# A change to a kernel

A Trainium2 kernel in Tile. Each change is traced through the code before it is run; then its result is given, and at the end why.

## The inputs

From the reference program:

~~~python
D_MODEL = 1024
BATCH = 1
SEQ = 256
DEPTH = 2
PLE_DIM = 256
HEAD_DIM = 64
DIFF_HEADS = 4
DSA_HEADS = 8
IDX_HEADS = 8
IDX_DIM = 64
TOPK_MAX = 256
N_GROUPS = 4
EXPERTS_PER_GROUP = 8
TOP_K_IN_GROUP = 2
D_EXPERT = 256
ROPE_THETA = 500000.0
ROT_DIM = HEAD_DIM // 4
Q_BLOCK = 128
LN_EPS = 1e-5
NEG_INF = -1e30
ALPHA = (2 * DEPTH) ** 0.25
BETA = (8 * DEPTH) ** -0.25
DIFF_WIDTH = DIFF_HEADS * 2 * HEAD_DIM
DSA_WIDTH = DSA_HEADS * HEAD_DIM
SPLIT_SIZES = (DIFF_WIDTH, DIFF_WIDTH, DIFF_WIDTH, DSA_WIDTH, DSA_WIDTH, DSA_WIDTH,
               IDX_HEADS * IDX_DIM, IDX_DIM, IDX_HEADS, D_MODEL, D_MODEL)
W_IN_COLS = sum(SPLIT_SIZES)
kernel_name = 'hybrid_diffattn_dsa_hiermoe_deepnorm'
_drawn_inputs = setup_inputs
def setup_inputs(seed: int = 0) -> dict:
    key = jax.random.key(seed)
    ks = jax.random.split(key, 24)
    L, D = DEPTH, D_MODEL
    G, E, F = N_GROUPS, EXPERTS_PER_GROUP, D_EXPERT
    nrm = lambda k, shape, scale: jax.random.normal(k, shape, jnp.float32) * scale
    return {
        'x': nrm(ks[0], (BATCH, SEQ, D), 1.0),
        'p': nrm(ks[1], (L, BATCH, SEQ, PLE_DIM), 1.0),
        'positions': jnp.broadcast_to(jnp.arange(SEQ, dtype=jnp.int32), (BATCH, SEQ)),
        'w_in': nrm(ks[2], (L, D, W_IN_COLS), D ** -0.5),
        'diff_lambda': nrm(ks[3], (L, 4, HEAD_DIM), 0.1),
        'diff_subln_g': 1.0 + nrm(ks[4], (L, 2 * HEAD_DIM), 0.01),
        'w_branch_diff': nrm(ks[5], (L, DIFF_WIDTH, D), DIFF_WIDTH ** -0.5),
        'w_branch_dsa': nrm(ks[6], (L, DSA_WIDTH, D), DSA_WIDTH ** -0.5),
        'w_out': nrm(ks[7], (L, D, D), BETA * D ** -0.5),
        'ln1_g': 1.0 + nrm(ks[8], (L, D), 0.01),
        'ln1_b': nrm(ks[9], (L, D), 0.01),
        'w_route_group': nrm(ks[10], (L, D, G), D ** -0.5),
        'b_route_group': nrm(ks[11], (L, G), 0.01),
        'w_route_expert': nrm(ks[12], (L, D, G * E), D ** -0.5),
        'b_route_expert': nrm(ks[13], (L, G * E), 0.01),
        'w_exp_gate': nrm(ks[14], (L, G, E, D, F), D ** -0.5),
        'w_exp_up': nrm(ks[15], (L, G, E, D, F), D ** -0.5),
        'w_exp_down': nrm(ks[16], (L, G, E, F, D), BETA * F ** -0.5),
        'w_ple': nrm(ks[17], (L, PLE_DIM, D), BETA * PLE_DIM ** -0.5),
        'w_ple_gate': nrm(ks[18], (L, D, D), D ** -0.5),
        'ln2_g': 1.0 + nrm(ks[19], (L, D), 0.01),
        'ln2_b': nrm(ks[20], (L, D), 0.01),
    }
def setup_inputs(seed=0):
    import zlib
    import numpy as np
    out = dict(_drawn_inputs(seed))
    spreads = {}
    factors = {'diff_lambda': 3.643,
     'diff_subln_g': 8.0,
     'ln1_g': 3.157,
     'ln1_b': 2.774,
     'b_route_group': 5.384,
     'b_route_expert': 6.103,
     'ln2_g': 3.479,
     'ln2_b': 3.238}
    for name, (base, spread) in spreads.items():
        noise = np.random.default_rng([zlib.crc32(name.encode()), seed]).standard_normal(out[name].shape)
        drawn = base * np.exp(spread * noise) if base else spread * noise
        out[name] = __import__('jax').numpy.asarray(drawn.astype(out[name].dtype))
    for name, factor in factors.items():
        out[name] = (out[name] * factor).astype(out[name].dtype)
    return out
~~~

## The kernel

This version passes the check below. Parts that the changes do not touch are left out, as marked.

~~~python
import math
from contextlib import ExitStack
import numpy as np
import concourse.bass as bass
import concourse.tile as tile
from concourse import mybir
from concourse.bass import ds
from concourse._compat import with_exitstack
F32 = mybir.dt.float32
F32R = mybir.dt.float32r
BF16 = mybir.dt.bfloat16
F16 = mybir.dt.float16
I32 = mybir.dt.int32
AF = mybir.ActivationFunctionType
OP = mybir.AluOpType
AX = mybir.AxisListType
PSUM = bass.MemoryType.PSUM
D = 1024
S = 256
DEPTH = 2
P = 128
KT = D // P
TT = S // P
HD = 64
ROT = 16
HALF = 8
THETA = 500000.0
TOPK = 64
NG, EPG = 4, 8
NE = NG * EPG
FE = 256
PLE = 256
EPS = 1e-5
NEG = -1e30
GONE = -3e38
TAKEN = -3.2e38
ALPHA = (2 * DEPTH) ** 0.25
FAR = 1000.0
NFIX = 6
NBIG = 12
SEC = ["iq", "sq", "sk", "sv", "dq", "dk", "dv", "ga0", "ga1", "gb0", "gb1"]
N_IN = 4 * len(SEC)
O_BR = N_IN
O_OUT = O_BR + 8
O_PLE = O_OUT + 8
O_PLG = O_PLE + 2
O_EXP = O_PLG + 8
N_SLOT = O_EXP + 6 * NE
class Arena:
    def __init__(self, n):
        self.n, self.clock, self.low = n, 0, n
        self.free_at = {b: b - n for b in range(n)}
    def take(self, load, young):
        assert self.free_at, "the arena is full"
        order = sorted(self.free_at, key=self.free_at.get)
        b = order[0] if load else order[max(0, len(order) - 1 - young)]
        del self.free_at[b]
        self.low = min(self.low, len(self.free_at))
        return b
    def give(self, b):
        self.clock += 1
        assert b not in self.free_at
        self.free_at[b] = self.clock
@with_exitstack
def tile_hybrid_trunk(ctx: ExitStack, tc: tile.TileContext, x_in, xT_in, pT_in, pos_in, ws, wik, wrt, lnv,
                      brt, lamv, sublnv, out, places=47, t2b=4, young=4, gsb=1, hTb=1, silb=2, nring=5, early=(4, 5, 6), nahead=4, apart=8, npre=36, wA=1, wB=1, wC=1, wD=1, wE=3, inorder=2, e0=3, e1=3,  nearly_=0, peng_=1, ifat=10, im=0, df=0, dh=15, nol=0, diag=1, rpool='0000', lastemb=1, lastat=6, pre_if=(4,5), npair=2, fh=False, fg=0, order=(0,1,10,2,3,4,5,6,7,8,9), engs=None, nemb=1, nwarm=9, nfine=2, nah=4, o1=False, o2=False, o3=True, o4=True, order2=True, pa=2, pb=7, f1=True):
    nc = tc.nc
    V, A, G = nc.vector, nc.scalar, nc.gpsimd
    class Tensor:
        last = None
        def matmul(self, *a, **k):
            self.last = nc.tensor.matmul(*a, **k)
        def transpose(self, *a, **k):
            self.last = nc.tensor.transpose(*a, **k)
    PE = Tensor()
    def behind(*instructions):
        c = ExitStack()
        for i in instructions:
            if i is not None:
                c.enter_context(tc.issue_after(i.ins))
        return c
    def in_turn():
        return tc.issue_after(PE.last.ins)
    cp = ctx.enter_context(tc.tile_pool(name="cp", bufs=1))
    wk = ctx.enter_context(tc.tile_pool(name="wk", bufs=2))
    ps = ctx.enter_context(tc.tile_pool(name="ps", bufs=4, space=PSUM))
    cnt = [0]
    def nm(s):
        cnt[0] += 1
        return f"{s}_{cnt[0]}"
    def acc():
        return ps.tile([P, 512], F32, tag="acc", bufs=4, name=nm("acc"))
    def bank():
        return ps.tile([P, 512], F32, tag="mm", bufs=4, name=nm("mm"))
    def wt(shape, dt, tag, bufs):
        return wk.tile(shape, dt, tag=tag, bufs=bufs, name=nm(tag))
    arena = Arena(places)
    class Held:
        def __init__(self, shape, dt=F32, load=False, place=None):
            self.b = arena.take(load, young) if place is None else place
            self.t = wk.tile([P, 1024], dt, tag=f"a{self.b}", bufs=1, name=nm("a"))
            if len(shape) == 2:
                names = "a b"
                self.v = self.t[:, :shape[0] * shape[1]].rearrange("p (a b) -> p a b", a=shape[0])
            else:
                self.v = self.t[:, :shape[0]]
        def free(self):
            arena.give(self.b)
    class Gathered:
        def __init__(self, held=True):
            self.h = Held([KT, P]) if held else None
            self.half = [self.h.v[:, 4 * i:4 * i + 4, :] if held else t2([P, 4, P]) for i in range(2)]
        def free(self):
            if self.h:
                self.h.free()
    def free(*hs):
        for h in hs:
            h.free()
    def load(l, i, shape):
        r = Held(shape, load=True)
        nc.sync.dma_start(r.t, ws[l, i])
        return r
    class Split:
        def __init__(self, nb):
            self.hi = [Held([4, S], F32R) for _ in range(nb // 4)]
            self.lo = [Held([4, S], F32R) for _ in range(nb // 4)]
        def get(self, k, t):
            ts = slice(t * P, (t + 1) * P)
            return self.hi[k // 4].v[:, k % 4, ts], self.lo[k // 4].v[:, k % 4, ts]
        def put(self, q, t, src):
            ts = slice(t * P, (t + 1) * P)
            split(self.hi[q].v[:, :, ts], self.lo[q].v[:, :, ts], src)
        def free(self):
            free(*self.hi, *self.lo)
    def t2(shape, dt=F32):
        return wt(shape, dt, "t2", t2b)
    def cuts(shape):
        t, at = t2(shape), [0]
        def cut(*shape, rows=P):
            n = math.prod(shape)
            c = t[:rows, at[0]:at[0] + n]
            at[0] += n
            assert at[0] <= 512
            names = "abc"[:len(shape)]
            return c.rearrange(f"p ({' '.join(names)}) -> p {' '.join(names)}", **dict(zip(names, shape)))
        return cut
    def bcast_load(src, offset, n, t):
        nc.sync.dma_start(t, bass.AP(tensor=src.tensor, offset=src.offset + offset, ap=[[0, P], [1, n]]))
    copied = [None, None]
    def split(hi, lo, src, eng=V):
        copied[0] = A.activation(hi, src, AF.Copy)
        copied[1] = eng.tensor_tensor(lo, src, hi, op=OP.subtract)
    if nwarm:
        z = t2([P, 512], BF16)
        V.memset(z, 0.0)
        b = bank()
        for _ in range(nwarm):
            PE.matmul(b, z[:, :P], z, start=True, stop=True)
        A.activation(wt([P, TT, 1], F32, "rs", 1)[:, 0], z[:, :1], AF.Sin)
    xT = Split(KT)
    ahead, ready = [], []
    nearly, peng = nearly_, peng_
    x0 = [Held([4, S]) for _ in range(2)]
    for k in range(0, KT, 2):
        w = Held([2, 512], load=True)
        ahead.append(w)
        step = 1 if k < nfine else 2
        for i in range(0, 2, step):
            c = slice(k % 4 + i, k % 4 + i + step)
            xv = x0[k // 4].v[:, c, :]
            nc.sync.dma_start(xv, xT_in[:, k + i:k + i + step, :])
            nc.sync.dma_start(w.t[:, i * 512:(i + step) * 512], ws[0, k // 2, :, i * 512:(i + step) * 512])
            split(xT.hi[k // 4].v[:, c, :], xT.lo[k // 4].v[:, c, :], xv)
    free(*x0)
    x = None
    identr = cp.tile([P, P], F32R, name="identr")
    ident = identr.bitcast(F32)
    identb = cp.tile([P, P], BF16, name="identb")
    trib = cp.tile([P, P], BF16, name="trib")
    onesb = cp.tile([P, P], BF16, name="onesb")
    cmb = cp.tile([P, S], BF16, name="cmb")
    iom = cp.tile([P, P], F16, name="iom")
    kbon = cp.tile([P, NE], F32, name="kbon")
    few = cp.tile([P, 8], F32, name="few")
    kid, mhalf, nlams = few[:, 0:2], few[:, 2:6], few[:, 6:6 + DEPTH]
    cs = cp.tile([P, TT, HALF], F32, name="cs")
    sn = cp.tile([P, TT, HALF], F32, name="sn")
    def causal(t):
        return cmb[:, P * (TT - 1 - t):]
    def constants():
        cut = cuts([P, 512])
        posi = wt([P, TT], I32, "rs", 1)
        A.dma_start(posi, pos_in)
        jp = t2([P, S], I32)
        G.iota(jp, pattern=[[1, S]], base=0, channel_multiplier=-1)
        jpf = t2([P, S])
        V.tensor_copy(jpf, jp)
        V.tensor_scalar(identr, jpf[:, :P], 0.0, None, op0=OP.is_equal)
# ... lines 199 to 201 left out
        V.tensor_scalar(cmb, jpf, float(P), NEG, op0=OP.is_gt, op1=OP.mult)
        G.iota(iom, pattern=[[1, P]], base=-int(FAR), channel_multiplier=0, allow_small_or_imprecise_dtypes=True)
        G.iota(kbon, pattern=[[-1, NE]], base=NE - 1, channel_multiplier=0, allow_small_or_imprecise_dtypes=True)
        V.tensor_scalar(kbon[:, :NFIX], kbon[:, :NFIX], 1.0e6, None, op0=OP.add)
        G.iota(kid[:, 0:1], pattern=[[0, 1]], base=0, channel_multiplier=1, allow_small_or_imprecise_dtypes=True)
        V.tensor_scalar(kid[:, 1:2], kid[:, 0:1], float(NFIX), 1.0e6, op0=OP.is_lt, op1=OP.mult)
        V.tensor_tensor(kid[:, 1:2], kid[:, 1:2], kid[:, 0:1], op=OP.subtract)
# ... lines 209 to 229 left out
        PIF = 3.14159250259
        V.tensor_scalar(ang, ang, PIF, -PIF, op0=OP.min, op1=OP.max)
        with tc.issue_after(copied[0].ins):
            A.activation(sn, ang, AF.Sin)
        V.tensor_scalar(kk, ang, -1.0, None, op0=OP.mult)
        V.tensor_tensor(ang, ang, kk, op=OP.max)
        V.tensor_scalar(ang, ang, -1.0, float(math.pi / 2), op0=OP.mult, op1=OP.add)
        with tc.issue_after(copied[0].ins):
            A.activation(cs, ang, AF.Sin)
    def factors(lv):
        cut = cuts([P, 512])
        lp, le = cut(DEPTH, 2, HD), cut(DEPTH, 2)
        lvv = lv.v.rearrange("p (l a b d) -> p l a b d", l=DEPTH, a=2, b=2)
        for l in range(DEPTH):
            V.tensor_tensor(lp[:, l], lvv[:, l, :, 0, :], lvv[:, l, :, 1, :], op=OP.mult)
        lv.free()
        V.tensor_reduce(le, lp, axis=AX.X, op=OP.add)
        A.activation(le, le, AF.Exp)
        V.tensor_tensor(nlams, le[:, :, 1], le[:, :, 0], op=OP.subtract)
        for l in range(DEPTH):
            V.tensor_scalar(nlams[:, l:l + 1], nlams[:, l:l + 1], -(0.8 - 0.6 * math.exp(-0.3 * l)), None, op0=OP.add)
    def mm3(o, xs, wh, wl, start, stop):
        PE.matmul(o, xs[0], wh, start=start, stop=False)
        PE.matmul(o, xs[0], wl, start=False, stop=False)
        PE.matmul(o, xs[1], wh, start=False, stop=stop)
    def parts(w, ring=None, eng=V, old=False):
        if ring:
            ring.append(ring.pop(0))
        r = Held([2, 512], F32R, load=old, place=ring[-1] if ring else None)
        split(r.v[:, 0, :], r.v[:, 1, :], w, eng)
        return r
    def proj(l, first, nk, xs, apart=0, ahead=(), ready=()):
        o = [acc() for _ in range(TT)]
        late = []
        def mm(t, kt, w):
            mm3(o[t], xs.get(kt, t), w.v[:, 0, :], w.v[:, 1, :], kt == 0, kt == nk - 1)
# ... lines 266 to 286 left out
    def small_T(o, xs, kt, wh, wl):
        hi, lo = xs.hi[kt // 4].v[:, kt % 4, :], xs.lo[kt // 4].v[:, kt % 4, :]
        PE.matmul(o, wh, hi, start=kt == 0, stop=False)
        PE.matmul(o, wl, hi, start=False, stop=False)
        PE.matmul(o, wh, lo, start=False, stop=kt == KT - 1)
    def transpose4(src, xs, q, t):
        b = bank()
        for j in range(4):
            PE.transpose(b[:, j * P:(j + 1) * P], src[:, j * P:(j + 1) * P], ident)
        xs.put(q, t, b.rearrange("p (j q) -> p j q", j=4))
    def wide(i, l):
        r = Held([D])
        nc.sync.dma_start(r.v[0:1], lnv[l, i:i + 1])
        G.partition_broadcast(r.v, r.v[0:1])
        return r
    def halves(x):
        return [[x[t].v[:, h * 512:(h + 1) * 512] for h in range(2)] for t in range(TT)]
    class Norm:
        def __init__(self, z, y, g, b, done, resid=None):
            self.z, self.y, self.g, self.b, self.done, self.resid = z, y, g, b, done, resid
            self.st = wt([P, TT, 2, 6], F32, "st", 1)
            self.mv = wt([P, TT, 2], F32, "mv", 1)
            self.rs = wt([P, TT, 1], F32, "rs", 1)
        def stats(self, t):
            for h in range(2):
                if self.resid:
                    self.resid(t, h)
                V.bn_stats(self.st[:, t, h, :], self.z[t][h])
            V.bn_aggr(self.mv[:, t, :], self.st[:, t])
            V.tensor_scalar(self.rs[:, t], self.mv[:, t, 1:2], EPS, None, op0=OP.add)
            return G.tensor_tensor(self.rs[:, t], self.rs[:, t], mhalf[:, :1], op=OP.pow)
        def apply(self, t, ordered=False):
            i = None
            for h in range(2):
                c = slice(h * 512, (h + 1) * 512)
                y = self.y[t].v[:, c]
                with behind(i if ordered else None):
                    V.scalar_tensor_tensor(y, self.z[t][h], self.mv[:, t, 0:1], self.g[:, c], op0=OP.subtract, op1=OP.mult)
                i = V.scalar_tensor_tensor(y, y, self.rs[:, t], self.b[:, c], op0=OP.mult, op1=OP.add)
                self.done(t, h)
            return i
    def rope(q, nh, E):
        cb = cs[:, :, None, :].to_broadcast([P, TT, nh, HALF])
        sb = sn[:, :, None, :].to_broadcast([P, TT, nh, HALF])
        qa, qb = q[:, :, :, 0:HALF], q[:, :, :, HALF:ROT]
        r = t2([P, 4, TT, 8, HALF])
        E.tensor_tensor(r[:, 0, :, :nh], qa, cb, op=OP.mult)
        E.tensor_tensor(r[:, 1, :, :nh], qb, sb, op=OP.mult)
        E.tensor_tensor(r[:, 2, :, :nh], qb, cb, op=OP.mult)
        E.tensor_tensor(r[:, 3, :, :nh], qa, sb, op=OP.mult)
        E.tensor_tensor(qa, r[:, 0, :, :nh], r[:, 1, :, :nh], op=OP.subtract)
        E.tensor_tensor(qb, r[:, 2, :, :nh], r[:, 3, :, :nh], op=OP.add)
    def heads_T(o, scale, late=False):
        q, qT = Held([TT, 512]), Held([4, S])
        for t in range(TT):
            A.activation(q.v[:, t, :], o[t], AF.Copy)
        rope(q.v.rearrange("p t (h d) -> p t h d", d=HD), 8, V)
        def turned_():
            for t in range(TT):
                b = bank()
                for j in range(4):
                    PE.transpose(b[:, j * P:(j + 1) * P], q.v[:, t, j * P:(j + 1) * P], ident)
                A.activation(qT.v[:, :, t * P:(t + 1) * P], b.rearrange("p (j q) -> p j q", j=4), AF.Copy, scale=scale)
            q.free()
# ... lines 351 to 356 left out
    for l in range(DEPTH):
# ... lines 358 to 360 left out
        ahead, ready = [], []
# ... lines 362 to 435 left out
        def softmax_rows(b, per, nk, sums):
            mx = wt([P, 4], F32, "mx", 4)
            V.tensor_reduce(mx[:, :per], b.rearrange("p (a k) -> p a k", k=nk), axis=AX.X, op=OP.max, negate=True)
            e = t2([P, 512])
            for i in range(per):
                A.activation(e[:, i * nk:(i + 1) * nk], b[:, i * nk:(i + 1) * nk], AF.Exp, bias=mx[:, i:i + 1],
                             accum_out=sums[i])
            return e
        def keys_first(e, n):
            b = bank()
            for j in range(n):
                PE.transpose(b[:, j * P:(j + 1) * P], e[:, j * P:(j + 1) * P], ident)
            eT = t2([P, 512])
            A.activation(eT[:, :n * P], b[:, :n * P], AF.Copy)
            return eT
        def projected_values(o):
            r = Held([TT, 512])
            for t in range(TT):
                A.activation(r.v[:, t, :], o[t], AF.Copy)
            return r
# ... lines 456 to 520 left out
        def gate(h, i):
            g = Held([TT, 512])
            o = proj(l, 28 + 8 * i + 4 * h, KT, xT)
            for t in range(TT):
                A.activation(g.v[:, t, :], o[t], AF.Sigmoid)
            return g
        qs = float(HD ** -0.5)
        index_key()
        def then(o, *qs):
            for q in qs:
                if hasattr(q, "later"):
                    with in_turn():
                        q.later()
            return o
# ... lines 535 to 567 left out
        pT = wt([P, 2, S], F32, "pT", 1)
# ... lines 569 to 579 left out
        for h in range(2):
            o = proj(l, O_BR + 4 * h + 2, 4, ybT)
            ms = [t2([P, 512]) for _ in range(TT)]
            for t in range(TT):
                V.tensor_tensor(ms[t], o[t], gates[2 * h + 1].v[:, t, :], op=OP.mult)
            o = proj(l, O_BR + 4 * h, 4, yaT)
            for t in range(TT):
                m = t2([P, 512])
                V.tensor_tensor(m, o[t], gates[2 * h].v[:, t, :], op=OP.mult)
                V.tensor_tensor(m, m, ms[t], op=OP.add)
# ... lines 590 to 597 left out
        for h in range(2):
            o[h] = proj(l, O_OUT + 4 * h, KT, mT, apart * h)
        mT.free()
        for b in ring:
# ... lines 602 to 605 left out
        def add_mix(t, h):
            xv = x[t].v[:, h * 512:(h + 1) * 512]
            V.scalar_tensor_tensor(xv, xv, ALPHA, o[h][t], op0=OP.mult, op1=OP.add)
        wple = {}
        class Embed:
            def __init__(self, q):
                self.q = q
                self.w = [load(l, O_PLG + 2 * q + k4, [4, 256]) for k4 in range(2)]
                if q % 2 == 0:
                    wple[q // 2] = load(l, O_PLE + q // 2, [4, 256])
            def run(self, t):
                self.products(t)
                self.gate()
                self.add(t)
            def products(self, t, some=range(KT + 2)):
                q, ts = self.q, slice(t * P, (t + 1) * P)
                if 0 in some:
                    self.b = bank()
                b = self.b
                for k in some:
                    if k < KT:
                        PE.matmul(b[:, :256], xtT[k // 4].v[:, k % 4, ts], self.w[k // 4].v[:, k % 4, :], start=k == 0,
                                  stop=False)
                    else:
                        PE.matmul(b[:, 256:], pT[:, k - KT, ts], wple[q // 2].v[:, 2 * (q % 2) + k - KT, :], start=False,
                                  stop=k == KT + 1)
            def gate(self):
                b = self.b
                g = wt([P, 256], F32, "sil", silb)
                A.activation(g, b[:, :256], AF.Sigmoid)
                V.tensor_tensor(g, g, b[:, 256:], op=OP.mult)
                e = t2([P, 2, 256], F32R)
                split(e[:, 0, :], e[:, 1, :], g)
                self.e = e
            def add(self, t):
                q, e = self.q, self.e
                yq = ya[t][q // 2][:, (q % 2) * 256:(q % 2 + 1) * 256]
                for i in range(2):
                    PE.matmul(yq, identr, e[:, i, :], start=False, stop=False)
                if t == TT - 1:
                    free(*self.w)
                    if q % 2:
                        wple[q // 2].free()
        xtT = [Held([4, S]) for _ in range(2)]
        logits = bank()
        ya = [[acc() for _ in range(2)] for _ in range(TT)]
        alphai = wt([P, 2 * P], F32, "hT", hTb)[:, :P]
        V.tensor_scalar(alphai, ident, ALPHA, None, op0=OP.mult)
        emb = {0: Embed(0)}
        def turn(t, h):
            b = bank()
            for j in range(4):
                PE.transpose(b[:, j * P:(j + 1) * P], x[t].v[:, h * 512 + j * P:h * 512 + (j + 1) * P], ident)
            A.activation(xtT[h].v[:, :, t * P:(t + 1) * P], b.rearrange("p (j q) -> p j q", j=4), AF.Copy)
        def route(t, some=range(KT)):
            for k in some:
                PE.matmul(logits[:, t * 36:(t + 1) * 36], xtT[k // 4].v[:, k % 4, t * P:(t + 1) * P], wr36.v[:, k, :],
                          start=k == 0, stop=k == KT - 1)
        def residual(t, h):
            PE.matmul(ya[t][h], alphai, x[t].v[:, h * 512:(h + 1) * 512], start=True, stop=False)
        def normed(t, h):
            if t == 0:
                turn(t, h)
            elif h == 0:
                for f in (lambda: residual(0, 0), lambda: route(0), lambda: emb[0].products(0, range(0, wA)),
                          lambda: turn(1, 0)):
                    with in_turn():
                        f()
            else:
                for f in (lambda: emb[0].products(0, range(wA, wB)), lambda: turn(1, 1), lambda: route(1, range(4)),
                          lambda: emb[0].products(0, range(wB, wC)), lambda: route(1, range(4, KT)),
                          lambda: residual(0, 1), lambda: residual(1, 0), lambda: residual(1, 1)):
                    with in_turn():
                        f()
                if wD > wC:
                    with in_turn():
                        emb[0].products(0, range(wC, wD))
        norm = Norm(halves(x), x, lng.v, lnb.v, normed, add_mix)
        for t in range(TT):
            norm.stats(t)
            norm.apply(t, o1 and t == 1)
        free(lng, lnb, wr36)
        lv = logits[:, :TT * 36].rearrange("p (t n) -> p t n", t=TT)
# ... lines 689 to 719 left out
        for t in range(TT):
            V.match_replace(two[:, t, :], em[:, t, :], el[:, t, :], TAKEN)
        V.tensor_scalar(two, two, TAKEN, None, op0=OP.is_equal)
        mk32 = cut(TT, NG, EPG // 2).bitcast(BF16)
        V.tensor_tensor(mk32, two[:, :, None, :].to_broadcast([P, TT, NG, EPG]), ohb, op=OP.mult)
        mkf = mk32.rearrange("p t g e -> p t (g e)")
        cw = wt([P, TT, NE], F32, "cw", 1)
        posm = wt([P, TT, NE], F32, "posm", 1)
        def places_of(b, mask, cols):
            n = cols.stop - cols.start
            PE.matmul(b[:, 0:n], trib, mask[:, 0, :], start=True, stop=True)
            PE.matmul(b[:, n:2 * n], onesb, mask[:, 0, :], start=True, stop=False)
            PE.matmul(b[:, n:2 * n], trib, mask[:, 1, :], start=False, stop=True)
            V.scalar_tensor_tensor(posm[:, :, cols], mask, -FAR, b[:, :2 * n].rearrange("p (t e) -> p t e", t=TT),
                                   op0=OP.mult, op1=OP.add)
        groups = [[(r, 2, 64)] for r in range(0, 2 * npair, 2)]
        small = NBIG
        for r in range(2 * npair, NBIG):
            n = min(2, NE - small)
            groups.append([(r, 1, 64)] + ([(small, n, 32)] if n else []))
            small += n
        while small < NE:
            n = min(4, NE - small)
            groups.append([(small, n, 32)])
            small += n
        if order:
            groups = [groups[i] for i in order]
        def experts(gi):
            c = 0
            for r, n, w in groups[gi]:
                for i in range(n):
                    yield r + i, slice(c, c + w)
                    c += w
        def strips(gi):
            same = len({w for _, _, w in groups[gi]}) == 1
            for i, (_, sl) in enumerate(experts(gi)):
                step = sl.stop - sl.start if same else 32
                for c in range(sl.start, sl.stop, step):
                    yield i, slice(c, c + step)
        def gather(gs, xg, halves=(0, 1)):
            for k4 in halves:
                b = bank()
                for k in range(4):
                    ks = slice((4 * k4 + k) * P, (4 * k4 + k + 1) * P)
                    for t in range(TT):
                        PE.matmul(b[:, k * P:(k + 1) * P], x[t].v[:, ks], gs[:, t, :], start=t == 0, stop=t == TT - 1)
                A.activation(xg.half[k4], b.rearrange("p (k s) -> p k s", k=4), AF.Copy)
        def ways(gs, weights, sT):
            b = bank()
            for t in range(TT):
                PE.transpose(b[:, t * P:(t + 1) * P], gs[:, t, :], ident)
            c = 2 * P
            for w in weights:
                n = w.shape[-1]
                for t in range(TT):
                    PE.matmul(b[:, c:c + n], gs[:, t, :], w[:, t, :], start=t == 0, stop=t == TT - 1)
                c += n
            V.tensor_copy(sT, b[:, :2 * P].rearrange("p (t q) -> p t q", t=TT))
            return b[:, 2 * P:c]
        marked = [None]
        def marks_of(gi):
            gs = wt([P, TT, P], F32, "gs", gsb)
            c = 0
            for r, n, w in groups[gi]:
                marked[0] = V.tensor_tensor(gs[:, :, c:c + n * w].rearrange("p t (e s) -> p t e s", e=n),
                                            iom[:, None, None, :w].to_broadcast([P, TT, n, w]),
                                            posm[:, :, r:r + n, None].to_broadcast([P, TT, n, w]), op=OP.is_equal)
                c += n * w
            return gs
        def ways_of(gi, gs):
            sT = wt([P, TT, P], F32R, "sT", 2)
            bw = ways(gs, [cw[:, :, r:r + n] for r, n, w in groups[gi]], sT)
            wsl = wt([P, 1], F32, "wsl", 3)
            for i, (r, sl) in enumerate(experts(gi)):
                V.tensor_copy(wsl[sl], bw[sl, i:i + 1])
            return sT, wsl
        def slots_of(gi):
            gs, xg = marks_of(gi), Gathered(gi >= fg)
            gather(gs, xg)
            return xg, *ways_of(gi, gs)
        b = bank()
        places = bank()
        with in_turn():
            for t in range(TT):
                PE.matmul(b[:NE, 0:NE], onesb[:, :NE], mkf[:, t, :], start=t == 0, stop=t == TT - 1)
            for t in range(TT):
                PE.matmul(b[:NE, NE:NE + 2], mkf[:, t, :], onesb[:, :2], start=t == 0, stop=t == TT - 1)
        with in_turn():
            places_of(places, mkf[:, :, :NFIX], slice(0, NFIX))
        gs = marks_of(0)
        with tc.issue_after(marked[0].ins):
            e8 = cut(TT, 8)
            V.tensor_scalar(mxr[:, 2, :], m8[:, :, 0], -1.0, None, op0=OP.mult)
# ... lines 813 to 823 left out
            cbf = comb.rearrange("p t g e -> p t (g e)")
            first = Gathered(fh)
            key = cut(NE, rows=NE)
            V.scalar_tensor_tensor(key, b[:NE, 0:NE], float(NE), kbon[:NE], op0=OP.mult, op1=OP.add)
# ... lines 828 to 834 left out
            V.tensor_copy(cw[:, :, :NFIX], cbf[:, :, :NFIX])
        with in_turn():
            emb[0].products(0, range(wD, wE))
        with in_turn():
            gather(gs, first, (0,))
        b = bank()
        with in_turn():
            PE.matmul(b[0:1, 2 * NE:3 * NE], kid[:NE, 0:1], perm, start=True, stop=True)
            PE.matmul(b[0:1, 3 * NE:4 * NE], kcol[:, 0:1], perm, start=True, stop=True)
        ids = wt([1, NE + 1], I32, "ids", 1)
        cmi = ids[:, NE:]
        V.tensor_copy(ids[:, :NE], b[0:1, 2 * NE:3 * NE])
        over = cut(NE, rows=1)
        for c, n in (slice(0, NBIG), 64.0), (slice(NBIG, NE), 32.0):
            V.tensor_scalar(over[:, c], b[0:1, 3 * NE + c.start:3 * NE + c.stop], n, None, op0=OP.subtract)
        with in_turn():
            b2 = bank()
            for t in range(TT):
                PE.transpose(b2[:NE, t * P:(t + 1) * P], cbf[:, t, :], ident)
            combT = wt([P, S], F32, "hT", hTb)[:NE]
            A.activation(combT, b2[:NE, :S], AF.Copy)
        cmx = cut(1, rows=1)
        V.tensor_reduce(cmx, over, axis=AX.X, op=OP.max)
        V.tensor_scalar(cmx, cmx, 0.0, None, op0=OP.max)
        V.tensor_copy(cmi, cmx)
        mks = cut(TT, NE // 2).bitcast(BF16)
        def between():
            with in_turn():
                gather(gs, first, (1,))
            with in_turn():
                for t in range(TT):
                    PE.matmul(b[:, t * NE:(t + 1) * NE], combT[:, t * P:(t + 1) * P], perm, start=True, stop=True)
            with in_turn():
                r = ways_of(0, gs)
            ranked = el4.rearrange("p t g e -> p t (g e)")
            V.tensor_copy(ranked, b[:, :2 * NE].rearrange("p (t e) -> p t e", t=TT))
            V.tensor_scalar(mks, ranked, 0.0, None, op0=OP.is_gt)
            V.tensor_copy(cw[:, :, NFIX:], ranked[:, :, NFIX:])
            return r
        ranks, fetched = {}, {}
        def fetch(r, j):
            if r >= NFIX and r not in ranks:
                ranks[r] = nc.sync.value_load(ids[0:1, r:r + 1], min_val=0, max_val=NE - 1)
            fetched[r, j] = Held([2, 512], load=True)
            if r < NFIX:
                src = ws[l, O_EXP + 6 * r + j]
            else:
                src = ws[l, ds(O_EXP + 6 * ranks[r] + j, 1)].rearrange("o p n -> (o p) n")
            nc.sync.dma_start(fetched[r, j].t, src)
        def weights_of(gi, js):
            for j in js:
                for r, _ in experts(gi):
                    if (r, j) not in fetched:
                        fetch(r, j)
            return [[fetched.pop((r, j)) for r, _ in experts(gi)] for j in js]
        def hidden_act(gu, wsl, sil):
            A.activation(sil, gu[:, :FE], AF.Sigmoid)
            V.scalar_tensor_tensor(sil, sil, wsl, gu[:, :FE], op0=OP.mult, op1=OP.mult)
            V.tensor_tensor(sil, sil, gu[:, FE:], op=OP.mult)
            return sil
        def turned(sil):
            b = bank()
            for f in range(2):
                PE.transpose(b[:, f * P:(f + 1) * P], sil[:, f * P:(f + 1) * P], ident)
            hT = wt([P, 2 * P], F32, "hT", hTb).rearrange("p (f s) -> p f s", f=2)
            A.activation(hT, b[:, :2 * P].rearrange("p (f s) -> p f s", f=2), AF.Copy)
            return hT
        def halves_of(yp):
            y = t2([P, 512], F32R), t2([P, 512], F32R)
            split(*y, yp)
            return y
        def combine(y, sT, h, t, stop=False):
            PE.matmul(ya[t][h], sT[:, t, :], y[0], start=False, stop=False)
            PE.matmul(ya[t][h], sT[:, t, :], y[1], start=False, stop=stop)
        def rest(r, start, chunks):
            er = nc.sync.value_load(ids[0:1, ds(r, 1)], min_val=0, max_val=NE - 1)
            def weights(j):
                w = Held([2, 512])
                nc.sync.dma_start(w.t, ws[l, ds(O_EXP + 6 * er + j, 1)].rearrange("o p n -> (o p) n"))
                return w
            pe_ = wt([P, 2, TT, 1], F32, "ce", 1)
            pe_, ce = pe_[:, 0], pe_[:, 1]
            V.tensor_copy(pe_, posm[:, :, ds(r, 1)])
            V.tensor_copy(ce, cw[:, :, ds(r, 1)])
            for c in range(chunks):
                g1 = wt([P, TT, P], F32, "gs", gsb)
                for t in range(TT):
                    V.tensor_scalar(g1[:, t, :], iom, float(start + P * c), pe_[:, t, :], op0=OP.add, op1=OP.is_equal)
                xg = Gathered()
                gather(g1, xg)
                sT = t2([P, TT, P], F32R)
                bw = ways(g1, [ce], sT)
                wsl = wt([P, 1], F32, "wsl", 3)
                V.tensor_copy(wsl, bw)
                gu = bank()
                for j in range(4):
                    w = weights(j)
                    for k in range(2):
                        kt = 2 * j + k
                        PE.matmul(gu, xg.half[kt // 4][:, kt % 4, :], w.v[:, k, :], start=kt == 0, stop=kt == KT - 1)
                    w.free()
                xg.free()
                hT = turned(hidden_act(gu, wsl, t2([P, FE])))
                yp = [bank() for _ in range(2)]
                for f in range(2):
                    w = weights(4 + f)
                    for h in range(2):
                        PE.matmul(yp[h], hT[:, f, :], w.v[:, h, :], start=f == 0, stop=f == 1)
                    w.free()
                for h in range(2):
                    y = halves_of(yp[h])
                    for t in range(TT):
                        combine(y, sT, h, t)
        for gi in range(len(groups)):
            for j in range(6):
                for r, _ in experts(gi):
                    if r < NFIX:
                        fetch(r, j)
        for q in range(1, 1 + nemb):
            emb[q] = Embed(q)
        def front(gi, xg, sT, wsl, between=None):
            wr = weights_of(gi, range(4))
            gu = bank()
            for kt in range(KT):
                for i, sl in strips(gi):
                    PE.matmul(gu[sl, :], xg.half[kt // 4][:, kt % 4, sl], wr[kt // 2][i].v[:, kt % 2, :],
                              start=kt == 0, stop=kt == KT - 1)
                if kt % 2:
                    free(*wr[kt // 2])
                if kt == KT // 2 - 1 and between:
                    sT, wsl = between()
            xg.free()
            return hidden_act(gu, wsl, wt([P, FE], F32, "sil", silb)), sT
        def back(gi, sil, sT):
            ysplit.clear()
            ysplits.clear()
            wr = weights_of(gi, range(4, 6))
            if gi == last and l < DEPTH - 1:
                ahead.extend(load(l + 1, i, [2, 512]) for i in range(len(ahead), KT // 2))
                ready.extend(parts(r.v[:, k, :], eng=G) for r in ahead[:nearly] for k in range(2))
            hT = turned(sil)
            ys = []
            for h in range(2):
                yp = bank()
                for f in range(2):
                    for i, sl in strips(gi):
                        PE.matmul(yp[sl, :], hT[:, f, sl], wr[f][i].v[:, h, :], start=f == 0, stop=f == 1)
                y = halves_of(yp)
                ysplits.append(copied[0])
                ysplit.append(copied[1])
                ys.append(y)
                for t in range(TT):
                    if gi < last:
                        combine(y, sT, h, t)
            free(*wr[0], *wr[1])
            return ys
        last = len(groups) - 1
        ysplit, ysplits, powers = [], [], []
        with in_turn():
            held = front(0, first, None, None, between)
        others = bank()
        with in_turn():
            places_of(others, mks[:, :, NFIX:], slice(NFIX, NE))
        for gi in range(len(groups)):
            if gi == e1:
                emb[0].products(0, range(wE, KT + 2))
                emb[0].gate()
                emb[0].add(0)
            if gi == e0:
                emb[0].run(1)
            if gi in early:
                q = 1 + early.index(gi)
                if q not in emb:
                    emb[q] = Embed(q)
                emb[q].run(0)
                if q < 3:
                    emb[q].run(1)
            if gi == ifat:
                for j in pre_if:
                    for r, _ in experts(gi):
                        fetch(r, j)
                if l < DEPTH - 1:
                    ahead.extend(load(l + 1, i, [2, 512]) for i in range(nah))
                most = nc.values_load(cmi[0:1, 0:1], min_val=0, max_val=S)
                with tc.If(most > 0):
                    with tc.For_i(0, NBIG, 1) as r:
                        rest(r, 64, 2)
                    with tc.For_i(NBIG, NE, 1) as r:
                        rest(r, 32, 1)
            after = front(gi + 1, *slots_of(gi + 1)) if gi + 1 < len(groups) else None
            if gi == lastat and (l == DEPTH - 1 or lastemb == 2):
                emb[3].run(1)
            ys, sT = back(gi, *held), held[1]
            held = after
            if gi == last - 1:
                lng, lnb = wide(2, l), wide(3, l)
                xn = [Held([D]) for _ in range(TT)]
                if l < DEPTH - 1:
                    xT = Split(KT)
        free(*xtT)
        def finish(t, h):
            c = slice(h * 512, (h + 1) * 512)
            if l < DEPTH - 1:
                transpose4(xn[t].v[:, c], xT, h, t)
            else:
                nc.sync.dma_start(out[:, t, c], xn[t].v[:, c])
        norm = Norm(ya, xn, lng.v, lnb.v, finish)
        ends = []
        for t in range(TT):
            if t == 1 and l < DEPTH - 1 and lastemb < 2:
                with behind(ends[0] if f1 else None):
                    emb[3].gate()
                emb[3].add(1)
            for h in range(2):
                combine(ys[h], sT, h, t, True)
            if t == 0 and l < DEPTH - 1 and lastemb < 2:
                emb[3].products(1)
            with behind((ysplit[1] if o3 else None) if t == 0 else (copied[1] if order2 else None)):
                power = norm.stats(t)
            ends.append(power)
            ends[t:] = [norm.apply(t, o2)]
            powers.append(power)
        lasts = copied[:]
        if l < DEPTH - 1:
            for k in range(KT):
                with behind(ysplits[min(k, 1)], powers[0] if k >= pa else None, powers[1] if k >= pb else None):
                    ready.append(parts(ahead[k // 2].v[:, k % 2, :], eng=G, old=True))
            free(*ahead)
        free(lng, lnb, *x)
        x = xn
def lay_out(inputs):
# ... lines 1066 to 1070 left out
    off["ga0"], off["ga1"], off["gb0"], off["gb1"] = off["ga"], off["ga"] + 512, off["gb"], off["gb"] + 512
    ws = np.empty((DEPTH, N_SLOT, P, 1024), np.float32)
    wik = np.empty((DEPTH, P, KT, 72), np.float32)
    wrt = np.empty((DEPTH, P, KT, 36), np.float32)
    def rows(w):
        return w.reshape(-1, 2, P, w.shape[-1]).transpose(0, 2, 1, 3).reshape(-1, P, 1024)
    for l in range(DEPTH):
        for i, s in enumerate(SEC):
            ws[l, 4 * i:4 * i + 4] = rows(w_in[l][:, off[s]:off[s] + 512])
        for h in range(2):
            c = slice(h * 512, (h + 1) * 512)
            ws[l, O_BR + 4 * h:O_BR + 4 * h + 2] = rows(f["w_branch_diff"][l][:, c])
            ws[l, O_BR + 4 * h + 2:O_BR + 4 * h + 4] = rows(f["w_branch_dsa"][l][:, c])
# ... lines 1084 to 1087 left out
        e = ws[l, O_EXP:].reshape(NE, 6, P, 1024)
        gu = e[:, :4].reshape(NE, 4, P, 2, 2, FE)
        for j, n in enumerate(("w_exp_gate", "w_exp_up")):
            gu[:, :, :, :, j, :] = f[n][l].reshape(NE, 4, 2, P, FE).transpose(0, 1, 3, 2, 4)
        e[:, 4:] = f["w_exp_down"][l].reshape(NE, 2, P, D)
        wik[l] = w_in[l][:, off["ik"]:off["ik"] + 72].reshape(KT, P, 72).transpose(1, 0, 2)
        wrt[l] = np.concatenate([f["w_route_group"][l], f["w_route_expert"][l]], axis=1).reshape(KT, P, 36).transpose(1, 0, 2)
    return {
        "x_in": np.ascontiguousarray(x.reshape(TT, P, D).transpose(1, 0, 2)),
        "xT_in": np.ascontiguousarray(x.T.reshape(KT, P, S).transpose(1, 0, 2)),
        "pT_in": np.ascontiguousarray(f["p"].reshape(DEPTH, S, 2, P).transpose(0, 3, 2, 1)),
        "pos_in": np.ascontiguousarray(f["positions"].reshape(TT, P).T),
        "ws": ws,
        "wik": wik,
        "wrt": wrt,
        "lnv": np.ascontiguousarray(np.stack([f["ln1_g"], f["ln1_b"], f["ln2_g"], f["ln2_b"]], axis=1)),
        "brt": np.ascontiguousarray(np.concatenate([f["b_route_group"], f["b_route_expert"]], axis=1)),
        "lamv": np.ascontiguousarray(f["diff_lambda"].reshape(DEPTH, 4 * HD)),
        "sublnv": np.ascontiguousarray(f["diff_subln_g"]),
    }
def kernel(**inputs):
    import concourse.bacc as _bacc
    import concourse.tile as _tile
    from concourse import mybir as _mybir
    from concourse.bass_utils import run_bass_kernel_spmd as _run
    nc = _bacc.Bacc("TRN2", target_bir_lowering=False, num_devices=1)
    arrays = lay_out(inputs)
    args = [nc.dram_tensor(n, a.shape, _mybir.dt.from_np(a.dtype), kind="ExternalInput").ap() for n, a in arrays.items()]
    o = nc.dram_tensor("out", (P, TT, D), _mybir.dt.float32, kind="ExternalOutput").ap()
    with _tile.TileContext(nc) as tc:
        tile_hybrid_trunk(tc, *args, o)
    r = _run(nc, [arrays], core_ids=[0])
# ... lines 1120 to 1122 left out
~~~

## The check

Each version is built for the chip and then run in the instruction-level simulator with its race detector on. The run must end, and the outputs must be finite and agree with the reference within bounds. A version can fail by a data race, a semaphore race, a deadlock, NaN or inf, wrong values, a read of memory that it has not written, or a refusal by the build. The simulator fills memory that was never written with NaN and refuses most reads of bytes that still belong to an earlier tile. Tile gives a tile its slot at its first write; tiles of one tag take their slots in the order in which the code first writes them, while other ready work may be reordered; a deadlock over slots is found when the kernel is built.

## Change 1, to the kernel above

~~~diff
--- before.py
+++ after.py
@@ -63,7 +63,7 @@
         self.free_at[b] = self.clock
 @with_exitstack
 def tile_hybrid_trunk(ctx: ExitStack, tc: tile.TileContext, x_in, xT_in, pT_in, pos_in, ws, wik, wrt, lnv,
-                      brt, lamv, sublnv, out, places=47, t2b=4, young=4, gsb=1, hTb=1, silb=2, nring=5, early=(4, 5, 6), nahead=4, apart=8, npre=36, wA=1, wB=1, wC=1, wD=1, wE=3, inorder=2, e0=3, e1=3,  nearly_=0, peng_=1, ifat=10, im=0, df=0, dh=15, nol=0, diag=1, rpool='0000', lastemb=1, lastat=6, pre_if=(4,5), npair=2, fh=False, fg=0, order=(0,1,10,2,3,4,5,6,7,8,9), engs=None, nemb=1, nwarm=9, nfine=2, nah=4, o1=False, o2=False, o3=True, o4=True, order2=True, pa=2, pb=7, f1=True):
+                      brt, lamv, sublnv, out, places=47, t2b=4, young=4, gsb=1, hTb=1, silb=2, nring=5, early=(4, 5, 6), nahead=4, apart=8, npre=36, wA=1, wB=1, wC=1, wD=1, wE=3, inorder=2, e0=3, e1=3,  nearly_=0, peng_=1, ifat=3, im=0, df=0, dh=15, nol=0, diag=1, rpool='0000', lastemb=1, lastat=6, pre_if=(4,5), npair=6, fh=False, fg=0, order=(0,1,2,6,3,7,4,8,5,9,10), engs=None, nemb=1, nwarm=9, nfine=2, nah=4, o1=False, o2=False, o3=True, o4=True, order2=True, pa=2, pb=7, f1=True):
     nc = tc.nc
     V, A, G = nc.vector, nc.scalar, nc.gpsimd
     class Tensor:
@@ -750,12 +750,6 @@
                 for i in range(n):
                     yield r + i, slice(c, c + w)
                     c += w
-        def strips(gi):
-            same = len({w for _, _, w in groups[gi]}) == 1
-            for i, (_, sl) in enumerate(experts(gi)):
-                step = sl.stop - sl.start if same else 32
-                for c in range(sl.start, sl.stop, step):
-                    yield i, slice(c, c + step)
         def gather(gs, xg, halves=(0, 1)):
             for k4 in halves:
                 b = bank()
@@ -892,11 +886,11 @@
             V.scalar_tensor_tensor(sil, sil, wsl, gu[:, :FE], op0=OP.mult, op1=OP.mult)
             V.tensor_tensor(sil, sil, gu[:, FE:], op=OP.mult)
             return sil
-        def turned(sil):
+        def turned(sil, hT):
             b = bank()
             for f in range(2):
                 PE.transpose(b[:, f * P:(f + 1) * P], sil[:, f * P:(f + 1) * P], ident)
-            hT = wt([P, 2 * P], F32, "hT", hTb).rearrange("p (f s) -> p f s", f=2)
+            hT = hT.rearrange("p (f s) -> p f s", f=2)
             A.activation(hT, b[:, :2 * P].rearrange("p (f s) -> p f s", f=2), AF.Copy)
             return hT
         def halves_of(yp):
@@ -934,7 +928,7 @@
                         PE.matmul(gu, xg.half[kt // 4][:, kt % 4, :], w.v[:, k, :], start=kt == 0, stop=kt == KT - 1)
                     w.free()
                 xg.free()
-                hT = turned(hidden_act(gu, wsl, t2([P, FE])))
+                hT = turned(hidden_act(gu, wsl, t2([P, FE])), t2([P, 2 * P]))
                 yp = [bank() for _ in range(2)]
                 for f in range(2):
                     w = weights(4 + f)
@@ -952,6 +946,10 @@
                         fetch(r, j)
         for q in range(1, 1 + nemb):
             emb[q] = Embed(q)
+        def strips(gi):
+            for i, (_, sl) in enumerate(experts(gi)):
+                for c in range(sl.start, sl.stop, 32):
+                    yield i, slice(c, c + 32)
         def front(gi, xg, sT, wsl, between=None):
             wr = weights_of(gi, range(4))
             gu = bank()
@@ -965,37 +963,32 @@
                     sT, wsl = between()
             xg.free()
             return hidden_act(gu, wsl, wt([P, FE], F32, "sil", silb)), sT
-        def back(gi, sil, sT):
+        def back(gi, hT):
             ysplit.clear()
             ysplits.clear()
             wr = weights_of(gi, range(4, 6))
             if gi == last and l < DEPTH - 1:
                 ahead.extend(load(l + 1, i, [2, 512]) for i in range(len(ahead), KT // 2))
                 ready.extend(parts(r.v[:, k, :], eng=G) for r in ahead[:nearly] for k in range(2))
-            hT = turned(sil)
             ys = []
             for h in range(2):
                 yp = bank()
                 for f in range(2):
                     for i, sl in strips(gi):
                         PE.matmul(yp[sl, :], hT[:, f, sl], wr[f][i].v[:, h, :], start=f == 0, stop=f == 1)
-                y = halves_of(yp)
+                ys.append(halves_of(yp))
                 ysplits.append(copied[0])
                 ysplit.append(copied[1])
-                ys.append(y)
-                for t in range(TT):
-                    if gi < last:
-                        combine(y, sT, h, t)
             free(*wr[0], *wr[1])
             return ys
         last = len(groups) - 1
         ysplit, ysplits, powers = [], [], []
         with in_turn():
-            held = front(0, first, None, None, between)
+            sil, sT = front(0, first, None, None, between)
         others = bank()
         with in_turn():
             places_of(others, mks[:, :, NFIX:], slice(NFIX, NE))
-        for gi in range(len(groups)):
+        def embeds(gi):
             if gi == e1:
                 emb[0].products(0, range(wE, KT + 2))
                 emb[0].gate()
@@ -1009,23 +1002,40 @@
                 emb[q].run(0)
                 if q < 3:
                     emb[q].run(1)
-            if gi == ifat:
-                for j in pre_if:
-                    for r, _ in experts(gi):
-                        fetch(r, j)
-                if l < DEPTH - 1:
-                    ahead.extend(load(l + 1, i, [2, 512]) for i in range(nah))
-                most = nc.values_load(cmi[0:1, 0:1], min_val=0, max_val=S)
-                with tc.If(most > 0):
-                    with tc.For_i(0, NBIG, 1) as r:
-                        rest(r, 64, 2)
-                    with tc.For_i(NBIG, NE, 1) as r:
-                        rest(r, 32, 1)
-            after = front(gi + 1, *slots_of(gi + 1)) if gi + 1 < len(groups) else None
             if gi == lastat and (l == DEPTH - 1 or lastemb == 2):
                 emb[3].run(1)
-            ys, sT = back(gi, *held), held[1]
-            held = after
+        def leftover(most):
+            with tc.If(most > 0):
+                with tc.For_i(0, NBIG, 1) as r:
+                    rest(r, 64, 2)
+                with tc.For_i(NBIG, NE, 1) as r:
+                    rest(r, 32, 1)
+        with in_turn():
+            hT = turned(sil, wt([P, 2 * P], F32, "hT", hTb))
+        with in_turn():
+            slots = slots_of(1)
+        for gi in range(len(groups)):
+            if gi == ifat:
+                most = nc.values_load(cmi[0:1, 0:1], min_val=0, max_val=S)
+            here = lambda: tc.manual_schedule(engines={mybir.EngineType.PE})
+            with here():
+                after = front(gi + 1, *slots) if gi < last else None
+            if gi == ifat:
+                leftover(most)
+            with here():
+                ys = back(gi, hT)
+                if gi + 2 <= last:
+                    marks, slots = marks_of(gi + 2), Gathered(gi + 2 >= fg)
+                    gather(marks, slots)
+                if gi < last:
+                    hT = turned(after[0], wt([P, 2 * P], F32, "hT", hTb))
+                    for h in range(2):
+                        for t in range(TT):
+                            combine(ys[h], sT, h, t)
+                    sT = after[1]
+                embeds(gi)
+                if gi + 2 <= last:
+                    slots = slots, *ways_of(gi + 2, marks)
             if gi == last - 1:
                 lng, lnb = wide(2, l), wide(3, l)
                 xn = [Held([D]) for _ in range(TT)]
~~~

### Trace

1. The diff, hunk by hunk.
- Signature: `ifat` 10→3, `npair` 2→6, new `order`.
- `strips` moves below `Embed` creation and always steps by 32 partitions of `gu`/`yp`.
- `turned` takes its destination as an argument.
- `rest` gives `turned` a "t2" tile instead of an "hT" tile.
- `back(gi, hT)` no longer transposes or combines, and returns four "t2" tiles.
- `front(0)` is unpacked into `sil, sT`.
- The embedding work goes into `embeds(gi)`, the overflow path into `leftover(most)`; the `pre_if` and `nah` loads vanish.
- The loop is pipelined: tags "hT" (1), "gs" (1), "sT" (2), "sil" (2), "wsl" (3), "mm" (4), "t2" (4), with PE under `tc.manual_schedule`.

2. Groups. `for r in range(0, 2 * npair, 2)` gives six pairs, r = 0..10. `range(12, NBIG)` is empty. The while loop adds r = 12, 16, 20, 24, 28, four experts of 32 each. That is 11 groups, `last` = 10, and `order` names each of 0..10 once. Widths 64 for r < 12 and 32 otherwise agree with `over` and with `rest(r, 64, 2)` and `rest(r, 32, 1)`. Each group fills 2·64 or 4·32 = 128 columns, so every row of `gu`, `xg` and `wsl` is written. No expert is lost.

3. Are the early groups readable early? Positions 0, 1, 2 are ranks 0–1, 2–3, 4–5, all below NFIX = 6; their `posm` comes from `places` and their `cw` from `cbf[:, :, :NFIX]`. Position 3 is ranks 12–15. Its marks are made in trip gi=1, after `places_of(others, ...)` and after `V.tensor_copy(cw[:, :, NFIX:], ...)` in `between`. Written before read.

4. Strips of 32. For a 64-wide expert `gu[0:32]` and `gu[32:64]` become separate accumulations, each with `start=kt == 0`. The Trainium skill's PSUM page says a first matmul clears written-bits over the bank in the 32-partition quadrants it writes, and that groups in different quadrants of one bank are independent. Starts 0, 32, 64, 96 are legal column tiles. `strips` is defined before the first `front` call, and nothing earlier calls it. The sums are unchanged.

5. "hT" with one buffer. `combT` is last read in `between`, inside `front(0)`; `turned(sil, ...)` follows. In trip gi, `back(gi, hT)` reads it, then `turned(after[0], ...)` writes the next. Across `leftover` at gi=3, hT(3) is live: would `rest` need a second slot of that tag? It now passes `t2([P, 2 * P])`, so no cycle.

6. "t2" inside `rest`. First writes: sT, sil, hT, y0, y1, then y0', y1'. With four slots, sT/sil/hT/y0 fill them. y1 needs one; sil was last read by the transposes, before the copy to hT, so its slot is free. hT is released after both `yp` are complete, serving y0'; y1' takes a slot once `combine(y, sT, 0, t)` has read the first pair. sT stays live, so the slots must come from a free pool, which is how Tile allocates. Is any other t2 tile live across the If? `ys` of trip 2 was combined in trip 2; ys(3) is made after it; `mks` and `ranked` have had their last reads; no embedding `e` has been written at this point in the layer. All four are available.

7. "t2" in the loop. `back` returns ys as four tiles, filling the tag. What is first written in that tag before the combines? `marks_of` uses "gs"; `Gathered(gi + 2 >= fg)` has fg=0, so it uses an arena place; `turned` uses "hT". Then the combines read all four. `embeds`, which takes t2 for `e`, stands after them. No cycle even with PE in written order.

8. The last trip: ys(10) holds four t2 tiles, and in layer 0 `emb[3].gate()` wants one before the t=1 combines. This tail lies outside `here()`, so PE is not bound to written order there. `combine(ys[0], sT, 0, 1)` writes `ya[1][0]`, while `emb[3].add(1)` writes `ya[1][1]`; the former can go ahead and release ys[0]. The change leaves this section and its t2 load as they were, so it does not close a new cycle.

9. "sT" and "gs". In trip gi, sT(gi) and sT(gi+1) are live. `combine` reads sT(gi), then `sT = after[1]`, and only then `ways_of(gi + 2, marks)` takes a slot. Two suffice. At gi=9 `sT` becomes sT(10); at gi=10 it is kept, and the tail uses that one: correct. "gs": gs(gi+2) is read by `gather` and by `ways_of` in the same trip, so the slot is free at the next `marks_of` and, in trip 3, for `g1` in `rest`, before marks(5).

10. "mm" banks. `emb[0].b` was opened in `normed` and is now still open during the If, since `embeds(3)` comes after it. Three banks remain. In `rest`: two gather banks, the ways bank, then `gu`, which waits for the first gather copy on ScalarE; then the transpose bank and two `yp`, with `gu` already read. No bank waits on later PE work. In the loop, `gu`, `yp`, gather, transpose and ways banks are each drained by ScalarE or VectorE without later PE work. The partial sums in `emb[0].b` keep their bank to themselves, so a start elsewhere cannot clear their bits.

11. "sil" and "wsl". sil(4) is live across the If, but `rest` uses t2 for its own. `embeds` takes its `g` after `turned(after[0], ...)` has read sil(gi+1). wsl(4) is consumed by `hidden_act` before the If; a slot is free.

12. Arena. Before `front(0)`: 36 fixed weights, x 2, `xtT` 2, emb[0] 2+1, emb[1] 2 = 45 of 47, as formed from the printed lines. `front(0)` frees 8, giving 37; `slots_of(1)` 38; after trip 0, 26; after trip 1, 14. Trip 2 loads 16 for ranks 12–15: 30, then 13, then 9 after `back(2)`, 10 with the gathered tile. In trip 3, `front(4)` peaks at 18. The end adds lng, lnb, xn, `Split(KT)`, four `ahead` and, in layer 0, eight `ready`, well inside 47. Each `free` follows its last read in the loop. The removed `nah` loads are made up by `range(len(ahead), KT // 2)` in `back(last)`, so `ahead[k // 2]` has four entries.

13. Embeddings. At gi=3 emb[0] finishes both t; gi=4 emb[1]; gi=5 emb[2]; gi=6 emb[3].run(0), then in layer 1 run(1). Layer 0 leaves run(1) to the tail. `add` runs once per (q, t), and `wple[0]` is freed after emb[1]'s t=1. `ysplit` and `ysplits` are refilled by `back(10)` before the tail indexes them.

14. Control flow. `most` reads `cmi` after its write. The rank values for 12–15 and 6–7 stay live over the If and are used afterwards by `back(3)` and `back(4)`; `ids` is not rewritten within the layer. The new call `tc.manual_schedule(engines={mybir.EngineType.PE})` has legal names in the module; how the builder treats it beside an If is not shown.

15. Weighing: the riskiest new access is keeping hT(3), both sT and `emb[0].b` live across the If while `rest` allocates. It closes at `t2([P, 2 * P])` and at the three free banks. The next is four live t2 tiles under fixed PE order, closed by the combines standing before `embeds(gi)`. No fault follows from the printed lines; the remaining risk is a slot cycle through the If or the manual schedule. The forecast is a pass.

Verdict before the run: it passes the check (chance of passing: 77 in 100).

### Result

The version deadlocked.

~~~text
DeadlockException: Deadlock detected!
Tile a_1114_5694 (needed by I-5695, InstDMACopy from kernel.py::121) is waiting for a slot of tag 'a3' of pool 'wk' (bufs=1); all of that tag's slots are held by a_277_1487.
Tile a_1117_5714 (needed by I-5715, InstDMACopy from kernel.py::121) is waiting for a slot of tag 'a37' of pool 'wk' (bufs=1); all of that tag's slots are held by a_278_1488.
Tile pT_1176_5989 (needed by I-5990, InstDMACopy from kernel.py::569) is waiting for a slot of tag 'pT' of pool 'wk' (bufs=1); all of that tag's slots are held by pT_276_1485.
Tile a_727_3736 (needed by I-3737, InstDMACopy from kernel.py::121) is waiting for a slot of tag 'a45' of pool 'wk' (bufs=1); all of that tag's slots are held by a_399_2078.
Tile a_728_3738 (needed by I-3739, InstDMACopy from kernel.py::121) is waiting for a slot of tag 'a2' of pool 'wk' (bufs=1); all of that tag's slots are held by a_400_2080.
Tile a_772_3971 (needed by I-3972, InstDMACopy from kernel.py::121) is waiting for a slot of tag 'a30' of pool 'wk' (bufs=1); all of that tag's slots are held by a_459_2308.
Tile a_773_3973 (needed by I-3974, InstDMACopy from kernel.py::121) is waiting for a slot of tag 'a38' of pool 'wk' (bufs=1); all of that tag's slots are held by a_460_2310.
Tile a_1024_5253 (needed by I-5254, InstDMACopy from kernel.py::121) is waiting for a slot of tag 'a46' of pool 'wk' (bufs=1); all of that tag's slots are held by a_391_2069.
Tile a_1027_5273 (needed by I-5274, InstDMACopy from kernel.py::121) is waiting for a slot of tag 'a19' of pool 'wk' (bufs=1); all of that tag's slots are held by a_392_2070.
Tile mm_557_2949 (needed by I-2920, BassTileConditionalBlock from kernel.py::1008) is waiting for a slot of tag 'mm' of pool 'ps' (bufs=4); only 1 of that tag's slots is held (by mm_407_2128), but this control-flow block can't start until as many are free as its body uses.
[cut]
~~~

## Trying a fix

The block of `tc.If(most > 0)` (I-2920, line 1008) needs tag 'mm', of which one slot is held by mm_407_2128; the block waits until as many slots are free as its body uses. The body of `rest` rotates through all four banks, so step 10 fails: three free banks do not admit it. Counted from `xtT` (391, 392), number 407 is the bank `emb[0].products(0, range(0, wA))` opens in `normed`. Its reader is `emb[0].gate()`. The change set `ifat=3` and put `embeds(gi)` behind `leftover`, so with `e0=3, e1=3` that reader follows the block, and `back(3)` stands before it in PE order. The other printed waits, all for later instructions, likely follow; the message is cut. The repair here drains the bank before the block. `e0=2, e1=2` does so, and keeps `ifat` and the pipelined order.

~~~diff
--- before.py
+++ after.py
@@ -64,5 +64,5 @@
 @with_exitstack
 def tile_hybrid_trunk(ctx: ExitStack, tc: tile.TileContext, x_in, xT_in, pT_in, pos_in, ws, wik, wrt, lnv,
-                      brt, lamv, sublnv, out, places=47, t2b=4, young=4, gsb=1, hTb=1, silb=2, nring=5, early=(4, 5, 6), nahead=4, apart=8, npre=36, wA=1, wB=1, wC=1, wD=1, wE=3, inorder=2, e0=3, e1=3,  nearly_=0, peng_=1, ifat=3, im=0, df=0, dh=15, nol=0, diag=1, rpool='0000', lastemb=1, lastat=6, pre_if=(4,5), npair=6, fh=False, fg=0, order=(0,1,2,6,3,7,4,8,5,9,10), engs=None, nemb=1, nwarm=9, nfine=2, nah=4, o1=False, o2=False, o3=True, o4=True, order2=True, pa=2, pb=7, f1=True):
+                      brt, lamv, sublnv, out, places=47, t2b=4, young=4, gsb=1, hTb=1, silb=2, nring=5, early=(4, 5, 6), nahead=4, apart=8, npre=36, wA=1, wB=1, wC=1, wD=1, wE=3, inorder=2, e0=2, e1=2,  nearly_=0, peng_=1, ifat=3, im=0, df=0, dh=15, nol=0, diag=1, rpool='0000', lastemb=1, lastat=6, pre_if=(4,5), npair=6, fh=False, fg=0, order=(0,1,2,6,3,7,4,8,5,9,10), engs=None, nemb=1, nwarm=9, nfine=2, nah=4, o1=False, o2=False, o3=True, o4=True, order2=True, pa=2, pb=7, f1=True):
     nc = tc.nc
     V, A, G = nc.vector, nc.scalar, nc.gpsimd
~~~

In trip 2 `embeds(2)` now finishes emb[0] for both t, so no "mm" bank is open when trip 3 reaches the block. Its two `e` tiles follow the combines that release `ys`, and its `g` tiles follow the read of sil(3); both are drained before the block, so "t2" has four free slots. "gs" and "wsl" are free too. The remaining risk is a second hidden slot wait, in the tail or beside the manual schedule. A pass is more likely than not. Chance of passing: 77 in 100.

The patched version passed the check.

The pass bears out the slot count at the block's entry: with `e0=2, e1=2` the build finds an order and the check's run ends with right values. It does not test the two values separately; nor was the patched version run on a chip. The patch cures the fault for the check. It gives up finishing `emb[0]` in trip 3, behind the If. `ifat=4` would also put that work ahead of the block, but was not tried.

## Why change 1 failed

The deciding rule comes from the message itself: a conditional block starts only when each tag has as many free slots as its body uses for tiles that hold none yet. Tile schedules such a block as one unit, so nothing inside it can help it start.

The earlier kernel ran its `gi == e1` lines at trip 3 and its If at `ifat=10`. Its bank for `emb[0]` was therefore read out long before the block.

On a chip. The build stops while the instructions are being ordered, so no program exists and nothing reaches a chip.

The trace in hindsight. Step 10 went wrong. It saw the right fact, that `emb[0].b` "is now still open during the If", and then reasoned "Three banks remain", letting slots be recycled inside `rest` one tile at a time. That assumed the block may start with fewer free slots than its body uses.

The order was in plain view: `leftover(most)` precedes `embeds(gi)` in the loop, and `ifat=3` equals `e1=3`. The pool had to be counted at the block's entry, not along its body.

Step 15 repeated the error by closing the risk "at the three free banks", although it did name "a slot cycle through the If" as a remaining risk. Step 6 counted the "t2" tag at the block's entry and found all four free; the same count for "mm" would have found three against the four that the body uses. Step 13 recorded that emb[0] finishes at `gi=3` without setting that against the If.

To carry over. When a change moves a Tile conditional block ahead of the code that finishes an open tile, count the free slots of each tag at the block's entry against all the slots its body uses for tiles that hold none yet. Recycling inside the body does not help the block start.
